# Block of sequence mixers, attention, gated recurrence and MLPs over 256 tokens

A Trainium2 kernel in Tile, and a series of changes to it. Each change is traced through the code, then its result is given.

The kernel runs four mixer phases and MLPs over 256 tokens of width 1024, with weights loaded in units of `[P, D]`. `split_w` turns each unit into a high part `wH` on ScalarE and a low part `wL` on VectorE or Pool, and each projection adds three matmul products in PSUM. `units` is a generator that splits up to `ahead` units beyond the one it yields, so tiles rotate through the few slots of their tag. While the code is traced, `start` and `spend` interleave Python generators such as `compress` with the projections according to a model clock. In the second phase `manual_schedule(engines=PE_ORDER)` keeps the tensor engine in that traced order, and Tile orders everything else by data and slot releases.

## The inputs

The reference program's inputs, by name, type and shape:

~~~text
x: float32 [1, 256, 1024]
c: float32 [1, 1024]
rel_bias: float32 [32, 16]
ada_w: float32 [2, 1024, 3072]
ada_b: float32 [2, 3072]
norm_g: float32 [2, 1024]
a_in_w: float32 [1, 1024, 4112]
a_conv_w: float32 [1, 4, 3072]
a_A_log: float32 [1, 8]
a_dt_bias: float32 [1, 8]
a_onorm_g: float32 [1, 128]
a_out_w: float32 [1, 1024, 1024]
kv_norm_g: float32 [1024]
kv_w: float32 [1024, 768]
cmp_pos_k: float32 [32, 64]
cmp_pos_v: float32 [32, 64]
cmp_k_w1: float32 [2048, 256]
cmp_k_w2: float32 [256, 64]
cmp_v_w1: float32 [2048, 256]
cmp_v_w2: float32 [256, 64]
b_in_w: float32 [1, 1024, 4144]
b_out_w: float32 [1, 1024, 1024]
final_g: float32 [1024]
norm_mix_2: float32 [2, 1024]
norm_mlp_2: float32 [2, 1024]
mlp_w1_2: float32 [2, 1024, 4096]
mlp_w2_2: float32 [2, 4096, 1024]
sb_w_qkv_2: float32 [1, 1024, 3072]
sb_w_o_2: float32 [1, 1024, 1024]
rg_w_in_2: float32 [1, 1024, 2048]
rg_conv_w_2: float32 [1, 4, 1024]
rg_conv_b_2: float32 [1, 1024]
rg_w_a_2: float32 [1, 16, 64, 64]
rg_b_a_2: float32 [1, 1024]
rg_w_x_2: float32 [1, 16, 64, 64]
rg_b_x_2: float32 [1, 1024]
rg_lambda_2: float32 [1, 1024]
rg_w_o_2: float32 [1, 1024, 1024]
norm_final_2: float32 [1024]
~~~

## The kernel

This version passes the check below. Parts that the changes do not touch are left out, as marked.

~~~python
import math
from contextlib import ExitStack
import numpy as np
import concourse.bass as bass
import concourse.tile as tile
from concourse import mybir
from concourse._compat import with_exitstack
F32 = mybir.dt.float32
F32R = mybir.dt.float32r
AF = mybir.ActivationFunctionType
OP = mybir.AluOpType
PSUM = bass.MemoryType.PSUM
DRAM = bass.MemoryType.DRAM
P = 128
T = 256
NB = 8
D = 1024
BIG = 1e30
EPS = 1e-6
NC = 15
_V = {}
def _vec_layout():
    at = 0
    for name, n in [
        ("ada_b0", 24), ("ada_b1", 24), ("norm_g0", 8), ("norm_g1", 8), ("kv_g", 8), ("final_g", 8),
        ("mix0", 8), ("mix1", 8), ("mlp0", 8), ("mlp1", 8), ("norm_final", 8), ("aconv", 96), ("rconv", 32),
        ("rconv_b", 8), ("rb_a", 8), ("rb_x", 8), ("lam", 8), ("onorm", 1), ("pos_k", 16), ("pos_v", 16),
        ("dt", 1), ("alog", 1),
    ]:
        _V[name] = (at, n)
        at += n
    return at
NV = _vec_layout()
_C = {}
def _const_layout():
    at = 0
    for name, n in [
        ("ident", 128), ("dmask", 128), ("lvl", 512), ("lv0", 32), ("bd32", 128), ("idp", 32), ("sel127", 128),
        ("flip", 128), ("rowmask", 1), ("sbmask", 384), ("lrev", 128),
    ]:
        _C[name] = (at, n)
        at += n
    return at
NCST = _const_layout()
def _consts():
    c = np.zeros((P, NCST), np.float32)
    def put(name, a):
        at, n = _C[name]
        c[:, at:at + n] = np.asarray(a, np.float32).reshape(P, n)
# ... lines 50 to 71 left out
def _bias_consts():
# ... lines 73 to 79 left out
    for k in range(384):
        if d[k] >= 0:
            c[b[k], k] = 1.0
        else:
            c[32:, k] = BIG
    return c
@with_exitstack
def block_kernel(ctx, tc, I, out, stop=None):
    nc = tc.nc
    pe, act, dve, pool, sync = nc.tensor, nc.scalar, nc.vector, nc.gpsimd, nc.sync
    cst = ctx.enter_context(tc.tile_pool(name="cst", bufs=1))
    wp = ctx.enter_context(tc.tile_pool(name="wp", bufs=4))
    xp = ctx.enter_context(tc.tile_pool(name="xp", bufs=2))
    sp = ctx.enter_context(tc.tile_pool(name="sp", bufs=2))
    psm = ctx.enter_context(tc.tile_pool(name="psm", bufs=2, space=PSUM))
    psd = ctx.enter_context(tc.tile_pool(name="psd", bufs=6, space=PSUM))
    dram = ctx.enter_context(tc.tile_pool(name="dram", bufs=1, space=DRAM))
    vec = cst.tile([P, NV], F32, name="vec")
    sync.dma_start(vec, I["vecs"])
    cc = cst.tile([P, NCST - 512], F32, name="cc")
    ones = cst.tile([P, P], F32, name="ones")
    pool.memset(ones, 1.0)
    def V(name, i=None):
        at, n = _V[name]
        return vec[:, at:at + n] if i is None else vec[:, at + i:at + i + 1]
    def C(name, a=0, n=None):
        at, m = _C[name]
        return cc[:, at + a:at + (m if n is None else a + n)]
    ident = C("ident")
    def bank():
        return psd.tile([P, 512], F32, name="bk")
    def load(name, u, p=None):
        raw = p.tile([P, D], F32, name="raw") if p else wp.tile([P, D], F32, name="raw", bufs=6)
        sync.dma_start(raw, I[name][u])
        return raw
    def split_w(raw_u, eng=None, p=wp, b=4):
        H = p.tile([P, 1024], F32R, name="wH", bufs=b)
        L = p.tile([P, 1024], F32R, name="wL", bufs=b)
        act.activation(H, raw_u, AF.Copy)
        (eng or dve).tensor_tensor(L, raw_u, H, OP.subtract)
        return H, L
    def units(name, us, on_pool=lambda u: False, ahead=1, raw=(), first=(), **k):
        yield from first[:-ahead]
        q = list(first[-ahead:])
        for i, u in enumerate(us):
            q.append(split_w(raw[i] if i < len(raw) else load(name, u), pool if on_pool(u) else dve, **k))
            if len(q) > ahead:
                yield q.pop(0)
        yield from q
    PE_ORDER = {mybir.EngineType.PE}
    early = []
    def ahead_of(name=None, us=()):
        if name:
            early.append([split_w(load(name, u), pool, wx) for u in us])
    clock = [0.0]
    queue = []
    def start(gen, wait=0.0):
        queue.append([clock[0] + wait, gen])
    def later(wait, cost, fn):
        def gen():
            fn()
            yield cost, None
        start(gen(), wait)
    def spend(cost):
        clock[0] += cost
        while queue:
            e = min(queue, key=lambda e: e[0])
            if e[0] > clock[0]:
                break
            cost, wait = next(e[1], (0.0, None))
            clock[0] += cost
            if wait is None:
                queue.remove(e)
            else:
                e[0] = clock[0] + wait
    def drain():
        while queue:
            spend(0.1)
    def proj(ps, W, X):
        for k in range(NB):
            proj_k(ps, W, X, k)
            spend(0.327)
    def proj_many(pss, Ws, X):
        for k in range(NB):
            for ps, W in zip(pss, Ws):
                proj_k(ps, W, X, k)
    def proj_k(ps, W, X, k, fresh=True, last=True):
        h, l = [w[:, k * P:(k + 1) * P] for w in W]
        xH, xL = X[0][k], X[1][k]
        pe.matmul(ps, h, xH, start=fresh and k == 0, stop=False)
        pe.matmul(ps, h, xL, start=False, stop=False)
        pe.matmul(ps, l, xH, start=False, stop=last and k == NB - 1)
    def split_x(x, k, g=None, tag="x"):
        H = xp.tile([P, T], F32R, name=f"{tag}H{k}")
        L = xp.tile([P, T], F32R, name=f"{tag}L{k}")
        if g is None:
            act.activation(H, x, AF.Copy)
            dve.tensor_tensor(L, x, H, OP.subtract)
        else:
            act.activation(H, x, AF.Copy, scale=g)
            dve.scalar_tensor_tensor(L, x, g, H, OP.mult, OP.subtract)
        return H, L
    def split_all(xs, g=None, tag="x"):
        r = [split_x(x, k, None if g is None else g(k), tag) for k, x in enumerate(xs)]
        return [a for a, _ in r], [b for _, b in r]
    def add_split(X, x, k, g=None):
        for a, b in zip(X, split_x(x, k, g)):
            a.append(b)
    def proj_t(ps, Ws, X, t, nk, n, u0=0, pin=False):
        for u, (H, L) in enumerate(Ws):
            for i in range(nk):
                k = (u0 + u) * nk + i
                h, l = H[:, i * n:(i + 1) * n], L[:, i * n:(i + 1) * n]
                s = slice(t * P, (t + 1) * P)
                first = pe.matmul(ps, X[0][k][:, s], h, start=(k == 0), stop=False)
                if pin and u + i == 0:
                    tc.keep_in_program_order(first)
                pe.matmul(ps, X[1][k][:, s], h, start=False, stop=False)
                pe.matmul(ps, X[0][k][:, s], l, start=False, stop=(k == NB - 1))
    class OutProj:
        def __init__(self, name, n=NB, on_pool=lambda u: False):
            self.u, self.n, self.k = units(name, range(n), on_pool), n, 0
            self.acc = None
        def step(self, y):
            if self.acc is None:
                self.acc = [p.tile([P, 512], F32, name=m).rearrange("p (a t) -> p a t", a=2)
                            for p, m in ((psm, "mm"), (psm, "mm"), (psd, "bk"), (psd, "bk"))]
            H, L = next(self.u)
            yH, yL = y
            end = self.k == self.n - 1
            for n in range(NB):
                o = self.acc[n // 2][:, n % 2, :]
                s = slice(n * P, (n + 1) * P)
                pe.matmul(o, H[:, s], yH, start=self.k == 0 and n % 2 == 0, stop=False)
                pe.matmul(o, H[:, s], yL, start=False, stop=False)
                pe.matmul(o, L[:, s], yH, start=False, stop=end and n % 2 == 1)
                spend(0.327)
            self.k += 1
        def out(self, n):
            return self.acc[n // 2][:, n % 2, :]
    def rsqrt(y, x, tag):
        n = int(np.prod(x.shape[1:]))
        t = sp.tile([P, 2, 16], F32, name=tag + "n")
        hx, t = t[:x.shape[0], 0, :n], t[:x.shape[0], 1, :n]
        if len(x.shape) == 3:
            hx, t = [v.rearrange("p (a b) -> p a b", a=x.shape[1]) for v in (hx, t)]
        i32 = mybir.dt.int32
# ... lines 227 to 229 left out
        for _ in range(3):
            if n <= 2:
# ... lines 232 to 234 left out
                for i in range(n):
                    c = slice(i, i + 1)
                    dve.scalar_tensor_tensor(y[:, c], t[:, c], 1.5, y[:, c], OP.add, OP.mult)
            else:
                dve.tensor_tensor(t, y, y, OP.mult)
                dve.tensor_tensor(t, t, hx, OP.mult)
                dve.scalar_tensor_tensor(y, t, 1.5, y, OP.add, OP.mult)
    def row_of(ps, col):
        return pe.transpose(ps, col.to_broadcast([P, P]), ident)
    class Stats:
        def __init__(self, n=1):
            self.ps = bank()[:, 0:2 * n].rearrange("p (t n) -> p t n", t=2)
            self.acc = []
        def square(self, x, k, g=1.0):
            s = xp.tile([P, T], F32, name=f"h{k}", bufs=1)
            act.activation(s, x, AF.Square, scale=g)
            if k:
                pool.tensor_tensor(self.acc[-1], self.acc[-1], s, OP.add)
            else:
                self.acc.append(s)
        def squares(self, xs, g=None):
            for k, x in enumerate(xs):
                self.square(x, k, g(k) if g else 1.0)
        def add(self, x, k):
            s = xp.tile([P, T], F32, name=f"h{k}", bufs=1)
            act.activation(s, x, AF.Square)
            for t in range(2):
                pe.matmul(self.ps[:, t, :], s[:, t * P:(t + 1) * P], ones[:, 0:1], start=k == 0 and t == 0, stop=k == NB - 1 and t == 1)
        def sums(self):
            for i, sq in enumerate(self.acc):
                for t in range(2):
                    pe.matmul(self.ps[:, t, i:i + 1], sq[:, t * P:(t + 1) * P], ones[:, 0:1], start=True, stop=True)
        def rstd_cols(self, tag):
            ms = sp.tile([P, 2], F32, name="ms")
            dve.tensor_scalar(ms, self.ps[:, :, 0], 1.0 / D, EPS, OP.mult, OP.add)
            rc = sp.tile([P, 2], F32, name=tag + "c")
            rsqrt(rc, ms, "ms")
            return rc
        def rstd(self, tag):
            rc = self.rstd_cols(tag)
            return rows_of(rc, tag), rc
    def rows_of(rc, tag):
        ps = psd.tile([P, T], F32, name="bk")
        for t in range(2):
            tc.keep_in_program_order(row_of(ps[:, t * P:(t + 1) * P], rc[:, t:t + 1]))
        r = sp.tile([P, T], F32, name=tag)
        act.activation(r, ps, AF.Copy)
        return r
    def lockstep(lanes, n=1):
        for _ in range(n):
            for l in list(lanes):
                if next(l, 1) == 1:
                    lanes.remove(l)
    def finish(xs):
        for k in range(NB):
            sync.dma_start(out[:, k, :], xs[k])
    def table(name):
        tc.keep_in_program_order(act.preload_act_table_set(name))
    table("natural_log_exp_and_others")
    crow = wp.tile([P, D], F32, name="raw", bufs=6)
    sync.dma_start(crow, I["c"].partition_broadcast(P))
    sil = cst.tile([P, D], F32, name="sil")
# ... lines 297 to 299 left out
    mods = [cst.tile([P, 24], F32, name=f"mod{l}") for l in range(2)]
    def ada(l, u, p=None):
        raw = load("ada", 24 * l + u, p)
        dve.tensor_tensor_reduce(out=raw, in0=raw, in1=sil, scale=1.0, scalar=V(f"ada_b{l}", u), op0=OP.mult, op1=OP.add,
                                 accum_out=mods[l][:, u:u + 1])
    def scale_(l, k):
        return mods[l][:, 2 * k:2 * k + 1]
    def shift_(l, k):
        return mods[l][:, 2 * k + 1:2 * k + 2]
    def gate_(l, k):
        return mods[l][:, 16 + k:17 + k]
    with ExitStack() as ph:
        ph.enter_context(tc.manual_schedule(engines={mybir.EngineType.PE, mybir.EngineType.SP}))
        dp = ph.enter_context(tc.tile_pool(name="dp", bufs=1))
        gs = dp.tile([P, NB], F32, name="gs")
        gb = dp.tile([P, NB], F32, name="gb")
        wba = dp.tile([P, NB, 64], F32, name="wba")
        with tc.tile_pool(name="ap", bufs=7) as ap:
            sync.dma_start(cc[:, 0:P], I["consts"][:, 0:P])
            x = []
            xa = xp.tile([P, NB, T], F32, name="r", bufs=1)
# ... lines 321 to 325 left out
            X = [], []
            for k in range(NB):
# ... lines 328 to 341 left out
                hk = xp.tile([P, T], F32, name=f"h{k}", bufs=1)
# ... lines 343 to 356 left out
        dq = ph.enter_context(tc.tile_pool(name="dq", bufs=2))
        coef = dp.tile([64, 1], F32, name="coef")
        lg = dp.tile([64, T], F32, name="lg")
        t1 = dp.tile([64, T], F32, name="lgt")
# ... lines 361 to 374 left out
        gcd = dram.tile([8, T], F32, name="gcd")
        sync.dma_start(gcd, lg[ar, :])
        E = dp.tile([P, 8, 2, P], F32, name="E")
        sync.dma_start(E, bass.AP(tensor=gcd[:].tensor, offset=gcd[:].offset, ap=[[0, P], [T, 8], [1, T]]))
        cb = dp.tile([P, 2, 64], F32, name="cb")
        gc = cb[:, :, 32:40]
        ngc = dp.tile([P, 2, 8], F32, name="ngc")
        eg = dp.tile([P, 8], F32, name="eg")
        egl = dp.tile([P, 8], F32, name="egl")
        fac = dp.tile([P, 2, 4, 2, 2], F32, name="fac")
        beta = dp.tile([P, 2, 8], F32, name="beta")
        pool.memset(fac, 128.0 ** -0.5)
        def decay():
            pcb = psd.tile([P, 2, 64], F32, name="bk")
# ... lines 389 to 397 left out
            pgl = psd.tile([P, 8], F32, name="bk")
# ... lines 399 to 403 left out
        awc = dp.tile([P, 96], F32, name="awc")
        dve.tensor_scalar(awc, V("aconv"), 0.5, None, OP.mult)
        ong = dp.tile([P, 1], F32, name="ong")
        dve.tensor_scalar(ong, V("onorm"), 0.5, None, OP.mult)
        qkv = {}
        oh = dp.tile([P, 4, 4], F32, name="oh")
# ... lines 410 to 413 left out
        def qkv_block(pr, i):
# ... lines 415 to 417 left out
            else:
                ps = psm.tile([P, T], F32, name="mm")
                proj(ps, next(wu), X)
            y = dq.tile([P, T], F32, name="cv", bufs=3)
# ... lines 422 to 425 left out
            f = dq.tile([P, T], F32, name=f"qkv{i}", bufs=4 if i in (2, 3) else 2)
# ... lines 427 to 430 left out
            if i < 4:
                sq = dq.tile([P, T], F32, name="sq", bufs=3)
                act.activation(sq, f, AF.Square)
                def sums():
                    if i == 0:
                        prow[pr] = bank()
                    pe.matmul(prow[pr][0:4, 0:T], oh[:, i], sq, start=i == 0, stop=i == 3)
                    if i == 3:
                        start(prepare(pr, pr % 2), 0.5)
# ... lines 440 to 444 left out
        def prepare(pr, lane):
# ... lines 446 to 448 left out
            col = dq.tile([P, 4, 2, 4], F32, name=f"col{lane}")
            rr, rf, xs = col[:, 0], col[:, 1], col[:, 2]
            nr = dq.tile([P, T], F32, name="sq", bufs=3)[0:4]
# ... lines 452 to 468 left out
            ma = dq.tile([P, 2, 2, 2, P], F32, name=f"ma{lane}")
            kq = dq.tile([P, 2, 2, 2, P], F32, name="kq", bufs=1)
# ... lines 471 to 480 left out
            rv = dq.tile([P, 2, 3, P], F32, name=f"rv{lane}")
# ... lines 482 to 497 left out
            q1 = dq.tile([P, 2, P], F32, name=f"q1{lane}")
# ... lines 499 to 502 left out
        def four(a):
            return a.unsqueeze(1).to_broadcast([P, 4, 32])
        def delta(pr, lane):
# ... lines 506 to 508 left out
            mb = dq.tile([P, 4, P], F32, name=f"mb{lane}", bufs=1)
            dve.tensor_tensor(mb, ma[:, :, :, 0, :].rearrange("p h c t -> p (h c) t"),
                              C("bd32").unsqueeze(1).to_broadcast([P, 4, P]), OP.mult)
            uc = dq.tile([P, 2, 4, 32], F32, name=f"qs{lane}", bufs=1)
# ... lines 513 to 519 left out
            for n in range(1, 5):
# ... lines 521 to 523 left out
                z = dq.tile([P, 4, 4, 32], F32, name=f"z{lane}", bufs=1)
# ... lines 525 to 538 left out
            z = dq.tile([P, 4, 64], F32, name=f"vn0{lane}", bufs=1)[:, :, 0:32]
            for o in od:
                act.activation(z[o], pz[o], AF.Copy)
            u = dq.tile([P, 4, P], F32, name=f"mb{lane}", bufs=1)
            ti = dq.tile([P, 4, 64], F32, name=f"S{lane}", bufs=1)[0:64]
# ... lines 544 to 560 left out
            w = dq.tile([P, 4, 64], F32, name=f"qs{lane}", bufs=1)
# ... lines 562 to 570 left out
            vn0 = dq.tile([P, 2, P], F32, name=f"vn0{lane}", bufs=1)
# ... lines 572 to 576 left out
            S = dq.tile([P, 2, P], F32, name=f"S{lane}", bufs=1)
# ... lines 578 to 584 left out
            r1 = dq.tile([P, 2, P], F32, name=f"z{lane}", bufs=1)
# ... lines 586 to 591 left out
            qs = dq.tile([P, 2, P], F32, name=f"qs{lane}", bufs=1)
# ... lines 593 to 598 left out
            vn1 = dq.tile([P, 2, P], F32, name=f"S{lane}", bufs=1)
# ... lines 600 to 606 left out
            o = dq.tile([P, 2, 3, P], F32, name=f"rv{lane}")[:, :, 0:2]
            ss = dq.tile([P, 2, 2, 2], F32, name=f"ss{lane}")
            act.activation(o[:, 0], po[:, 0], AF.Copy)
            dve.tensor_tensor(o[:, 1], po[:, 1], qs, OP.add)
            for c in range(2):
                for h2 in range(2):
                    act.activation(sp.tile([P, T], F32, name="sq")[:, 0:P], o[:, c, h2, :], AF.Square, accum_out=ss[:, 0, c, h2:h2 + 1])
# ... lines 614 to 625 left out
            oT = dq.tile([P, 2, T], F32, name=f"ma{lane}")
# ... lines 627 to 630 left out
        def z_block(hd):
            ps = psm.tile([P, T], F32, name="mm")
            proj(ps, next(wu), X)
            e = xp.tile([P, T], F32, name=f"h{hd}", bufs=1)
            act.activation(e, ps, AF.Tanh, scale=0.5)
            dve.scalar_tensor_tensor(e, e, 1.0, ps, OP.add, OP.mult)
            return e
        sz = []
        for pr in range(4):
            for i in range(6):
                qkv_block(pr, i)
                if pr == 0 and i < 2:
                    sz.append(z_block(i))
            if pr < 2:
                start(delta(pr, pr % 2))
        ys = []
        op = OutProj("a_out", on_pool=lambda u: True)
        def y_split():
            hd = len(ys)
            if hd < len(sz) and o_all[hd // 2] is not None:
                y = dq.tile([P, T], F32, name="cv", bufs=3)
                dve.tensor_tensor(y, o_all[hd // 2][:, hd % 2, :], sz[hd], OP.mult)
                ys.append(split_x(y, hd, ong))
        for hd in range(2, 8):
            sz.append(z_block(hd))
            y_split()
        for hd in range(8):
            while len(ys) <= hd:
                spend(0.1)
                y_split()
# ... lines 661 to 668 left out
        S = [], []
# ... lines 670 to 675 left out
    with ExitStack() as ph:
        np_ = ph.enter_context(tc.tile_pool(name="np", bufs=1))
        cs = ExitStack()
        cp = cs.enter_context(tc.tile_pool(name="cp", bufs=1))
        bc = cp.tile([48, 384], F32, name="bc")
        sync.dma_start(bc[0:32], I["bias_c"][0:32])
        rbm = cp.tile([16, 384], F32, name="rbm")
        sync.dma_start(rbm, I["bias_c"][32:48])
        rb = cp.tile([32, 16], F32, name="rb")
# ... lines 685 to 688 left out
        bd = dram.tile([16, 384], F32, name="bd")
        sync.dma_start(bd, rbm)
        Bn = np_.tile([P, 16, T], F32, name="Bn")
        for a in range(0, 16, 4):
            src = bd[a:a + 4, :]
            sync.dma_start(Bn[:, a:a + 4, :], bass.AP(tensor=src.tensor, offset=src.offset,
                                                      ap=[[1, P], [384, 4], [1, T]]))
        ku = units("kv_b", range(4), on_pool=lambda u: True)
        kps = [bank()[:, 0:T] for _ in range(4)]
        for i in (0, 2):
            proj_many(kps[i:i + 2], [next(ku), next(ku)], S)
            if i == 0:
                st.sums()
# ... lines 702 to 705 left out
        VV = np_.tile([P, 2, T], F32, name="VV")
        vu = list(units("kv_v", range(2), on_pool=lambda u: True))
        vps = [psm.tile([P, T], F32, name="mm") for _ in range(2)]
        rs, rc = st.rstd("rs")
        for t in range(2):
            proj_t(vps[t], vu, S, t, 4, T, pin=True)
        gs = np_.tile([P, NB], F32, name="gs")
        h = []
        X = [], []
        for k in range(NB):
            hk = xp.tile([P, T], F32, name=f"h{k}", bufs=1)
# ... lines 717 to 719 left out
            add_split(X, hk, k)
            h.append(hk)
        for t in range(2):
            act.activation(VV[:, t, :], vps[t], AF.Copy, scale=rc[:, t:t + 1])
        KK = cp.tile([P, 2, T], F32, name="KK")
# ... lines 725 to 727 left out
        def stack_k(x, name):
            H = [np_.tile(list(x.shape), F32R, name=f"{name}{g}") for g in range(2)]
            L = np_.tile(list(x.shape), F32R, name=f"{name}L")
            for g in range(2):
                act.activation(H[g][half[g]], x[half[g]], AF.Copy)
                act.activation(H[g][half[1 - g]], x[half[g]], AF.Copy)
                dve.tensor_tensor(L[half[g]], x[half[g]], H[g][half[g]], OP.subtract)
            return H, L
        def score(ps, q, g, k):
            pe.matmul(ps, q, k[0], start=True, stop=False)
            pe.matmul(ps, q[half[g]], k[1], start=False, stop=True)
        KH, KL = stack_k(KK, "KK")
        tk = [cp.tile([P, 2, T], F32, name=f"tk{i}") for i in range(2)]
# ... lines 741 to 744 left out
                dve.tensor_tensor(tk[i][64:128, g, 0:T - 1], kps[i][r, 1:], rs[r, 1:], OP.mult)
        kc = cp.tile([P, 16], F32, name="kc")
        pool.memset(kc, 0.0)
        vc = np_.tile([16, P], F32, name="vc")
        w2 = np_.tile([P, 2, 2, 64], F32, name="w2")
        sync.dma_start(w2, I["cmp_w2"])
        cu = units("cmp_w1", range(8), on_pool=lambda u: u%2==0, ahead=2, p=cp, b=3)
        def compress(i):
            blk = cp.tile([P, 16, 2, 16], F32, name="blk")
            pool.memset(blk, 0.0)
            for g in range(2):
                tv = tk[i][:, g, :].rearrange("p (c i w) -> p i c w", i=8, w=2)
                for a in range(2):
                    pos = V("pos_v" if i else "pos_k")[:, 8 * a:8 * a + 8]
                    pool.tensor_tensor(blk[:, 8 * a:8 * a + 8, g, 0:NC], tv[:, :, a:a + NC, 0],
                                       pos.unsqueeze(2).to_broadcast([P, 8, NC]), OP.add)
            blk = blk.rearrange("p m g c -> p m (g c)")
            b2 = cp.tile([P, 16, 2, 32], F32R, name=f"b2")
            act.activation(b2[:, :, 0], blk, AF.Copy)
            dve.tensor_tensor(b2[:, :, 1], blk, b2[:, :, 0], OP.subtract)
            ps = bank()[0:64, 0:T]
            for u in range(4):
                H, L = next(cu)
                for m in range(4):
                    c = slice(m * T, m * T + T)
                    def high(**k):
                        pe.matmul(ps, b2[:, 4 * u + m].rearrange("p a c -> p (a c)"), H[:, c], **k)
                    if u + m == 0:
                        high(start=True, stop=False)
                    pe.matmul(ps[0:32], b2[:, 4 * u + m, 0], L[:, c], start=False, stop=False)
                    if u + m > 0:
                        high(start=False, stop=u + m == 6)
                yield 0.86, 2.0
            if i == 0:
                start(compress(1))
            hd = cp.tile([32, T], F32, name="hd")
            act.activation(hd, ps[32:64], AF.Copy)
            dve.tensor_tensor(hd, hd, ps[0:32], OP.add)
            ht = cp.tile([32, T], F32, name="ht")
            act.activation(ht, hd, AF.Tanh, scale=0.5)
            dve.scalar_tensor_tensor(ht, ht, 1.0, hd, OP.add, OP.mult)
            yield 0.0, 2.2
            pht = bank().rearrange("p (a t) -> p a t", a=2)
            for hh in range(2):
                pe.transpose(pht[:, hh, 0:32], ht[:, hh * P:hh * P + P], ident[0:32, 0:32])
            hs = cp.tile([P, 2, 32], F32, name="hs")
            act.activation(hs, pht[:, :, 0:32], AF.Copy)
            yield 0.2, 0.6
            pc = bank()
            for g in range(2):
                for hh in range(2):
                    b = hs[:, hh, g * 16:g * 16 + NC]
                    if i == 0:
                        pe.matmul(pc[64 * g:64 * g + 64, 0:NC], w2[:, 0, hh, :], b, start=(hh == 0), stop=(hh == 1))
                    else:
                        pe.matmul(pc[0:NC, 64 * g:64 * g + 64], b, w2[:, 1, hh, :], start=(hh == 0), stop=(hh == 1))
            if i == 0:
                act.activation(kc[:, 0:NC], pc[:, 0:NC], AF.Copy, scale=0.5)
                kcs.extend(stack_k(kc, "kc"))
            else:
                act.activation(vc[0:NC], pc[0:NC, 0:P], AF.Copy, scale=0.5)
            yield 0.9, None
        wg = cp.tile([P, NB, 48], F32, name="wg")
        sync.dma_start(wg, I["w_gate"])
        G = np_.tile([P, 2, 3, 16], F32, name="G")
        def gates():
            pg = bank()
            for t in range(2):
                for k in range(NB):
                    pe.matmul(pg[:, 48 * t:48 * t + 48], h[k][:, t * P:(t + 1) * P], wg[:, k, :],
                              start=(k == 0), stop=(k == NB - 1))
            gr = cp.tile([P, 96], F32, name="gr")
            act.activation(gr, pg[:, 0:96], AF.Copy)
            yield 3.4, 0.6
            pg = bank()
            pe.matmul(pg[:, 0:96], C("flip"), gr, start=True, stop=True)
            act.activation(G.rearrange("p t b h -> p (t b h)"), pg[:, 0:96], AF.Tanh, scale=0.5)
            dve.tensor_scalar(G, G, 1.0, 0.25, OP.add, OP.mult)
            dve.tensor_scalar(G[:, 0, 0, :], G[:, 0, 0, :], C("rowmask"), None, OP.mult)
            yield 0.2, None
        kcs = []
        seq = list(range(5))
        for j in range(NB):
            seq.extend(range(8 + 3 * j, 11 + 3 * j))
            if j < 3:
                seq.append(5 + j)
        bu = units("b_in", seq, ahead=1, on_pool=lambda u: False)
        q = []
        def query():
            j = len(q)
            ps = psm.tile([P, T], F32, name="mm")
            proj(ps, next(bu), X)
            qj = [np_.tile([P, T], F32R, name=f"q{j}{g}") for g in range(2)]
            for g in range(2):
                a, b, c = [v.rearrange("p (t x) -> p t x", t=2) for v in (qj[g][half[g]], qj[g][half[1 - g]], ps[half[g]])]
                act.activation(a, c[:, :, ::-1], AF.Copy, scale=-0.125)
                dve.scalar_tensor_tensor(b, c[:, :, ::-1], -0.125, a, OP.mult, OP.subtract)
            q.append(qj)
        ph.enter_context(tc.manual_schedule(engines=PE_ORDER))
        start(compress(0), 2)
        for j in range(5):
            query()
            if j == 2:
                start(gates(), 0.0)
        drain()
        cs.close()
        nq = ph.enter_context(tc.tile_pool(name="nq", bufs=2))
        y_all = [None] * NB
        flip = C("flip")
        def heads(j):
            N0 = nq.tile([P, 2, 288], F32, name="N0")
            N1 = nq.tile([P, 2, 512], F32, name="N1")
            st = nq.tile([P, 2, 2, 2, 3], F32, name="st")
            mn, sm = st[:, 0], st[:, 1]
            Pv = []
            for g in range(2):
# ... lines 861 to 867 left out
                B = Bn[:, hd, :]
# ... lines 869 to 873 left out
                ]
                Pv.append(pv)
                for t in range(2):
                    for b in range(3):
# ... lines 878 to 887 left out
            for g in range(2):
                for t in range(2):
                    for b in range(3):
                        n = Pv[g][t][b][0]
                        (dve if t else pool).tensor_scalar(n, n, sm[:, g, t, b:b + 1], None, OP.mult)
            yield 1.1, 9
            pts = []
            for g in range(2):
                pt = nq.tile([P, 2, 384], F32, name="pt")
                pc_ = nq.tile([16, T], F32, name="pc")
                for b in range(2):
# ... lines 899 to 904 left out
                    if b == 0:
                        act.activation(pt[:, b, :], tb[:, 0:384], AF.Copy)
                    else:
                        dve.tensor_copy(pt[:, b, :], tb[:, 0:384])
                    act.activation(pc_[0:n, b * P:b * P + P], tb[0:n, 384:512], AF.Copy)
                pts.append((pt, pc_))
                yield 0.9, 0.8
            oA, oB = bank().rearrange("p (a t) -> p a t", a=2), bank()
            for g in range(2):
                r = slice(64 * g, 64 * g + 64)
                pt, pc_ = pts[g]
                for b in range(2):
                    v0, v1 = VV[:, 0, b * P + 64 * g:b * P + 64 * g + 64], VV[:, 1, b * P + 64 * g:b * P + 64 * g + 64]
                    pe.matmul(oA[r, b, 0:P], v0, pt[:, b, 0:P], start=True, stop=True)
                    pe.matmul(oA[r, b, P:T], v0, pt[:, b, P:T], start=True, stop=False)
                    pe.matmul(oA[r, b, P:T], v1, pt[:, b, T:], start=False, stop=True)
                pe.matmul(oB[r, 0:P], vc[0:7, r], pc_[0:7, 0:P], start=True, stop=True)
                pe.matmul(oB[r, P:T], vc[0:NC, r], pc_[0:NC, P:T], start=True, stop=True)
                if g == 0:
                    yield 1.1, 0.6
            y = nq.tile([P, T], F32, name="y")
            t1 = nq.tile([P, T], F32, name="yt")
            dve.tensor_tensor(y, oA[:, 0, :], sz[j][1], OP.mult)
            dve.tensor_tensor(t1, oA[:, 1, :], sz[j][2], OP.mult)
            pool.tensor_tensor(y, y, t1, OP.add)
            dve.tensor_tensor(t1, oB[:, 0:T], sz[j][0], OP.mult)
            pool.tensor_tensor(y, y, t1, OP.add)
            y_all[j] = split_x(y, j)
            yield 1.1, None
        sz = []
        for j in range(NB):
            start(heads(j))
            zz = []
            for b in range(3):
                ps = psm.tile([P, T], F32, name="mm")
                proj(ps, next(bu), X)
                e = nq.tile([P, T], F32, name=f"sz{b}")
                act.activation(e, ps, AF.Tanh, scale=0.5)
                dve.scalar_tensor_tensor(e, e, 1.0, ps, OP.add, OP.mult)
                zz.append(e)
                if b == 2:
                    sz.append(zz)
            if j < 3:
                query()
            ada(1, 16 + j)
        op = OutProj("b_out")
        while op.k < 8:
            while y_all[op.k] is None:
                spend(0.1)
# ... lines 954 to 956 left out
        fg = np_.tile([P, NB], F32, name="fg")
        dve.tensor_tensor(fg, V("final_g"), V("mix0"), OP.mult)
        S = [], []
        for k in range(NB):
            dve.scalar_tensor_tensor(x[k], op.out(k), gate_(1, k), x[k], OP.mult, OP.add)
            add_split(S, x[k], k, fg[:, k:k + 1])
            st.square(x[k], k)
        st.squares(x, lambda k: V("final_g", k))
    if stop == "B":
        return finish(x)
    wx = ctx.enter_context(tc.tile_pool(name="wx", bufs=4))
    with ExitStack() as ph:
        np_ = ph.enter_context(tc.tile_pool(name="bp", bufs=1))
        nq = ph.enter_context(tc.tile_pool(name="bq", bufs=2))
        cm = np_.tile([P, 512], F32, name="cm")
        sync.dma_start(cm, I["consts"][:, NCST - 512:])
        sbmask, lrev = cm[:, 0:384], cm[:, 384:]
        VV = np_.tile([P, 2, D], F32, name="VV")
        vps = []
        for c in range(2):
            ps = [bank() if c else psm.tile([P, 512], F32, name="mm") for _ in range(2)]
            for u, W in enumerate(units("sb_v", range(4 * c, 4 * c + 4))):
                for t in range(2):
                    proj_t(ps[t], [W], S, t, 2, 512, u)
            vps.append(ps)
            if c == 0:
                st.sums()
        nn = sp.tile([P, 4, 2], F32, name="nn")
# ... lines 985 to 1000 left out
        y_all = [None] * NB
        su = units("sb_qk", range(16))
        table("natural_log_exp_and_others")
        sp8 = cst.tile([P, 2, NB], F32, name="sp8")
# ... lines 1005 to 1010 left out
        def sb_heads(j, q, k):
            zm = nq.tile([P, 2, 384], F32, name="zm")
            sf = nq.tile([P, 2, 384], F32, name="sf")
# ... lines 1014 to 1025 left out
            for g in range(2):
                rb_ = bank()
                pe.matmul(rb_[:, 0:384], lrev, sf[:, g, :], start=True, stop=False)
                pe.matmul(rb_[:, P:T], ones, sf[:, g, T:], start=False, stop=True)
                dve.tensor_tensor(zm[:, g, :], zm[:, g, :], rb_[:, 0:384], OP.subtract)
            act.activation(zm, zm, AF.Exp)
            yield
            ob = bank()
            for g in range(2):
# ... lines 1035 to 1037 left out
                pe.matmul(ob[r, 0:P], v0, zm[:, g, 0:P], start=True, stop=True)
                pe.matmul(ob[r, P:T], v0, zm[:, g, P:T], start=True, stop=False)
                pe.matmul(ob[r, P:T], v1, zm[:, g, T:], start=False, stop=True)
            y_all[j] = split_x(ob[:, 0:T], j)
        lanes = []
        for j in range(NB):
            qk = []
            for i in range(2):
                ps = psm.tile([P, T], F32, name="mm")
                proj(ps, next(su), S)
                f = nq.tile([P, T], F32, name=f"qk{i}", bufs=3)
                dve.scalar_tensor_tensor(f, ps, 1.0 if i else 0.125, rs, OP.mult, OP.mult)
                qk.append(f)
                lockstep(lanes, 1)
            lanes.append(sb_heads(j, *qk))
        ahead_of("mlp1_0", range(4))
        op = OutProj("sb_o")
# ... lines 1055 to 1061 left out
        S = [], []
# ... lines 1063 to 1068 left out
    def mlp(l, S, st, g_next, *then):
        nf = 32
        with tc.tile_pool(name=f"mp{l}", bufs=2) as mp, tc.manual_schedule(engines=PE_ORDER):
            w1u = units(f"mlp1_{l}", range(4, nf), first=early.pop())
            ps = [bank()[:, 0:T] for _ in range(3)]
            proj_many(ps, [next(w1u) for _ in range(3)], S)
            st.sums()
            rc = st.rstd_cols("rs")
            ps.append(bank()[:, 0:T])
            proj(ps[3], next(w1u), S)
            r = rows_of(rc, "rs")
            op = OutProj(f"mlp2_{l}", nf)
            us = []
            def square(ps):
                re = mp.tile([P, T], F32, name="re")
                u = mp.tile([P, T], F32, name="u")
                dve.tensor_tensor(re, ps, r, OP.mult)
                dve.scalar_tensor_tensor(u, re, 0.0, re, OP.max, OP.mult)
                uH = mp.tile([P, T], F32R, name="uH", bufs=6)
                uL = mp.tile([P, T], F32R, name="uL", bufs=6)
                act.activation(uH, u, AF.Copy)
                dve.tensor_tensor(uL, u, uH, OP.subtract)
                us.append((uH, uL))
            for f in range(4, nf):
                p = bank()[:, 0:T]
                proj(p, next(w1u), S)
                if f == 4:
                    for q in ps:
                        square(q)
                op.step(us.pop(0))
                square(p)
                if f == nf - 6:
                    ahead_of(*then)
            for u in us:
                op.step(u)
            st = Stats()
            S = [], []
            for k in range(NB):
                dve.tensor_tensor(x[k], op.out(k), x[k], OP.add)
                if g_next:
                    add_split(S, x[k], k, V(g_next, k))
                else:
                    st.add(x[k], k)
            if g_next:
# ... lines 1113 to 1117 left out
    with ExitStack() as ph:
        np_ = ph.enter_context(tc.tile_pool(name="rp", bufs=1))
        nq = ph.enter_context(tc.tile_pool(name="rq", bufs=2))
        bdw = [np_.tile([P, NB, P], F32, name=f"bd{i}") for i in range(2)]
        for i in range(2):
            sync.dma_start(bdw[i], I["rg_bd"][i])
        hb = np_.tile([P, 2, NB], F32, name="hb")
# ... lines 1125 to 1136 left out
        def evacuate(ps):
            xr = nq.tile([P, T], F32, name="xr", bufs=6)
            dve.tensor_tensor(xr, ps, rs, OP.mult)
            return xr
        def recurrent(k, xr, wait):
            at = _V["rconv"][0] + k
            w = [vec[:, at + 8 * t:at + 8 * t + 1] for t in range(4)]
            xc = nq.tile([P, T], F32, name="xc", bufs=4)
# ... lines 1145 to 1147 left out
            def gates():
                pr = bank().rearrange("p (a t) -> p a t", a=2)
                ri = nq.tile([P, 2, T], F32, name="ri")
                for a in range(2):
                    pe.matmul(pr[:, a, :], bdw[a][:, k, :], xc, start=True, stop=True)
                for a in range(2):
                    act.activation(ri[:, a, :], pr[:, a, :], AF.Tanh, bias=hb[:, a, k:k + 1], scale=0.5)
                wv = nq.tile([P, T], F32, name="wv")
                a_ = np_.tile([P, T], F32, name=f"a{k}")
                dve.tensor_scalar(wv, ri[:, 0, :], 1.0, sp8[:, 1, k:k + 1], OP.add, OP.mult)
                act.activation(a_, wv, AF.Exp, scale=-1.0)
                act.activation(wv, wv, AF.Tanh)
                m_ = np_.tile([P, T], F32, name=f"m{k}")
                last[0] = act.activation(m_, a_, AF.Square)
                dve.scalar_tensor_tensor(m_, m_, 1.0, wv, OP.add, OP.mult)
                b_ = np_.tile([P, T], F32, name=f"b{k}")
                dve.scalar_tensor_tensor(b_, ri[:, 1, :], 1.0, xc, OP.add, OP.mult)
                bt[k] = a_, m_, b_
            later(wait, 0.87, gates)
        def scan(k):
            a_, m_, b_ = bt[k]
            with tc.issue_after(last[0].ins):
                last[0] = act.activation(m_, m_, AF.Sqrt, scale=0.0625)
            dve.tensor_tensor(b_, b_, m_, OP.mult)
            dve.tensor_tensor_scan(b_, a_, b_, 0.0, OP.mult, OP.add)
        def gelu(k, u):
            t1 = nq.tile([P, T], F32, name="t1")
            act.activation(t1, u, AF.Square)
            dve.tensor_scalar(t1, t1, 0.044715, 1.0, OP.mult, OP.add)
            dve.tensor_tensor(t1, t1, u, OP.mult)
            with tc.issue_after(last[0].ins):
                act.activation(t1, t1, AF.Tanh, scale=math.sqrt(2.0 / math.pi))
            dve.scalar_tensor_tensor(u, t1, 1.0, u, OP.add, OP.mult)
            b_ = bt[k][2]
            dve.tensor_tensor(u, b_, u, OP.mult)
            y_all[k] = split_x(u, k)
        last = [None]
        xrs = [evacuate(p) for p in first]
        for k in range(4, NB):
            ps = psm.tile([P, T], F32, name="mm")
# ... lines 1188 to 1194 left out
        for k in range(NB):
            ps = psm.tile([P, T], F32, name="mm")
# ... lines 1197 to 1209 left out
        S = [], []
# ... lines 1211 to 1226 left out
def _pack_b(w):
    k, n = w.shape
    return w.reshape(k // P, P, n // P, P).transpose(2, 1, 0, 3).reshape(n // P, P, k)
def _fm(v):
    return np.asarray(v).reshape(-1, P).T
def pack(inp):
    g = {k: np.asarray(v) for k, v in inp.items()}
    A = {}
    A["x"] = g["x"][0].T.reshape(NB, P, T).transpose(1, 0, 2)
    vecs = np.zeros((P, NV), np.float32)
    def put(name, a):
        at, n = _V[name]
        vecs[:a.shape[0], at:at + n] = a
# ... lines 1240 to 1278 left out
    def pack_t(w, kb):
        n = D // kb
        w = w.reshape(NB // kb, kb, P, w.shape[1] // n, n).transpose(3, 0, 2, 1, 4)
        return w.reshape(-1, P, D)
# ... lines 1283 to 1315 left out
def kernel(**inputs):
    import concourse.bacc as bacc
    from concourse.bass_utils import run_bass_kernel_spmd
    arrays = pack(inputs)
    nc = bacc.Bacc("TRN2", target_bir_lowering=False, num_devices=1)
    I = {k: nc.dram_tensor(k, a.shape, mybir.dt.from_np(a.dtype), kind="ExternalInput").ap() for k, a in arrays.items()}
    out = nc.dram_tensor("out", (P, NB, T), F32, kind="ExternalOutput").ap()
    with tile.TileContext(nc, schedule_with_timeline_sim=True) as tc:
        block_kernel(tc, I, out)
    r = run_bass_kernel_spmd(nc, [arrays], core_ids=[0])
    y = r.results[0]["out"]
    return np.ascontiguousarray(y.transpose(1, 0, 2).reshape(D, T).T).reshape(1, T, D)
~~~

## The check

Each version is built for the chip and then run in the instruction-level simulator with its race detector on. The run must end, and the outputs must be finite and agree with the reference within bounds. A version can fail by a data race (a PSUM bank conflict among them), a semaphore race, a deadlock, NaN or inf, wrong values, a read of memory that it has not written, or a refusal by the build. The simulator fills memory that was never written with NaN and refuses most reads of bytes that still belong to an earlier tile. Tile gives a tile its slot at its first write; tiles of one tag take their slots in the order in which the code first writes them, while other ready work may be reordered; a deadlock over slots is found when the kernel is built.

## Change 1, to the kernel above

~~~diff
--- before.py
+++ after.py
@@ -759,12 +759,11 @@
                     pool.tensor_tensor(blk[:, 8 * a:8 * a + 8, g, 0:NC], tv[:, :, a:a + NC, 0],
                                        pos.unsqueeze(2).to_broadcast([P, 8, NC]), OP.add)
             blk = blk.rearrange("p m g c -> p m (g c)")
-            b2 = cp.tile([P, 16, 2, 32], F32R, name=f"b2")
+            b2 = cp.tile([P, 16, 2, 32], F32R, name="b2", bufs=2)
             act.activation(b2[:, :, 0], blk, AF.Copy)
             dve.tensor_tensor(b2[:, :, 1], blk, b2[:, :, 0], OP.subtract)
             ps = bank()[0:64, 0:T]
-            for u in range(4):
-                H, L = next(cu)
+            for u, (H, L) in enumerate(units("cmp_w1", range(4 * i, 4 * i + 4), on_pool=lambda u: u%2==0)):
                 for m in range(4):
                     c = slice(m * T, m * T + T)
                     def high(**k):
~~~

The change gives b2 two slots and has each compress call draw its four cmp_w1 units from its own units generator, with the default wp pool, four slots and ahead=1, leaving cu unused. Two things are to be checked: whether the wH and wL slots of wp suffice for bu and compress together in tensor-engine program order, and whether each compress call gets its own four cmp_w1 units in order.

`bu` has `ahead=1`, so during a query two of its units are live: the one `proj` reads and the next. A compress step adds two more, the unit it reads and the one after. That makes four tiles for `wH` and four for `wL`, and each tag has four slots in wp (`b=4`). A further split reuses a compress unit or a query unit whose matmuls were already emitted, so every release lies earlier in tensor-engine order than the matmul that needs the slot. compress(1) starts behind the loop of compress(0), so no third stream draws on the tag.

`range(4 * i, 4 * i + 4)` is 0 to 3, then 4 to 7. The generator yields its first unit after splitting two and finishes with `yield from q`, so `enumerate` pairs u = 0 to 3 with the units in order and `b2[:, 4 * u + m]` meets its own weights. The body of `cu` is never entered, so its 24 KiB of cp tiles disappear while b2 gains 4 KiB.

Verdict: it passes the check.

Result: the version passed the check.

## Change 2, to the kernel above

~~~diff
--- before.py
+++ after.py
@@ -748,7 +748,6 @@
         vc = np_.tile([16, P], F32, name="vc")
         w2 = np_.tile([P, 2, 2, 64], F32, name="w2")
         sync.dma_start(w2, I["cmp_w2"])
-        cu = units("cmp_w1", range(8), on_pool=lambda u: u%2==0, ahead=2, p=cp, b=3)
         def compress(i):
             blk = cp.tile([P, 16, 2, 16], F32, name="blk")
             pool.memset(blk, 0.0)
@@ -763,8 +762,7 @@
             act.activation(b2[:, :, 0], blk, AF.Copy)
             dve.tensor_tensor(b2[:, :, 1], blk, b2[:, :, 0], OP.subtract)
             ps = bank()[0:64, 0:T]
-            for u in range(4):
-                H, L = next(cu)
+            for u, (H, L) in enumerate(units("cmp_w1", range(4 * i, 4 * i + 4), on_pool=lambda u: u%2==0, ahead=2, p=cp, b=3)):
                 for m in range(4):
                     c = slice(m * T, m * T + T)
                     def high(**k):
@@ -775,8 +773,6 @@
                     if u + m > 0:
                         high(start=False, stop=u + m == 6)
                 yield 0.86, 2.0
-            if i == 0:
-                start(compress(1))
             hd = cp.tile([32, T], F32, name="hd")
             act.activation(hd, ps[32:64], AF.Copy)
             dve.tensor_tensor(hd, hd, ps[0:32], OP.add)
@@ -823,11 +819,11 @@
             dve.tensor_scalar(G[:, 0, 0, :], G[:, 0, 0, :], C("rowmask"), None, OP.mult)
             yield 0.2, None
         kcs = []
-        seq = list(range(5))
+        seq = list(range(6))
         for j in range(NB):
             seq.extend(range(8 + 3 * j, 11 + 3 * j))
-            if j < 3:
-                seq.append(5 + j)
+            if j < 2:
+                seq.append(6 + j)
         bu = units("b_in", seq, ahead=1, on_pool=lambda u: False)
         q = []
         def query():
@@ -842,8 +838,10 @@
             q.append(qj)
         ph.enter_context(tc.manual_schedule(engines=PE_ORDER))
         start(compress(0), 2)
-        for j in range(5):
+        for j in range(6):
             query()
+            if j == 1:
+                start(compress(1))
             if j == 2:
                 start(gates(), 0.0)
         drain()
@@ -944,7 +942,7 @@
                 zz.append(e)
                 if b == 2:
                     sz.append(zz)
-            if j < 3:
+            if j < 2:
                 query()
             ada(1, 16 + j)
         op = OutProj("b_out")
~~~

The change gives each compress call its own cmp_w1 generator in cp, starts compress(1) after the second query, and moves a sixth query ahead of drain, with seq and the later queries adjusted. Two things are to be checked: whether the order of seq matches the order of the next(bu) calls, and whether compress(1) can get the slot of b2 without waiting on matmuls that come later in program order.

`seq` is now 0 to 5, then 8, 9, 10, 6, 11, 12, 13, 7, 14 and onward. Six queries take the first six, the sz loop takes three per j, and `query()` follows for j = 0 and 1. All 32 entries meet 6 + 24 + 2 calls in order.

Count the clock from `start(compress(0), 2)`. The seventh `spend(0.327)` of query 0 gives 2.289 and emits step u = 0. With 0.86 and 2.0 added, u = 1 is due at 5.149 and comes at 5.438, and u = 2 is due at 8.298. Query 1 ends at 6.952. The first spend of query 2 gives 7.279, and compress(1) emits its first matmuls there.

Those matmuls read a new b2, and b2 has one slot in cp. The old b2 holds it until u = 2 and u = 3 of compress(0) have read it. In the order kept by `PE_ORDER` these two stand behind the matmuls that wait for b2. The circle is closed.

Verdict: it deadlocks.

Result: the version deadlocked.

~~~text
DeadlockException: Deadlock detected!
Tile b2_3502 (needed by I-3503, InstActivation from kernel.py::762) is waiting for a slot of tag 'b2' (without tag= or offset=, a tile's tag is its name) of pool 'cp' (bufs=1); all of that tag's slots are held by b2_3396.
Tile wH_3514 (needed by I-3516, InstActivation from kernel.py::118) is waiting for a slot of tag 'wH' (without tag= or offset=, a tile's tag is its name) of pool 'cp' (bufs=3); all of that tag's slots are held by wH_3414, wH_3462, wH_3508.
Tile wH_3738 (needed by I-3740, InstActivation from kernel.py::118) is waiting for a slot of tag 'wH' (without tag= or offset=, a tile's tag is its name) of pool 'wp' (bufs=4); all of that tag's slots are held by wH_3438, wH_3489, wH_3592, wH_3680.
[cut]
~~~

## Change 3, to the kernel above

~~~diff
--- before.py
+++ after.py
@@ -748,7 +748,6 @@
         vc = np_.tile([16, P], F32, name="vc")
         w2 = np_.tile([P, 2, 2, 64], F32, name="w2")
         sync.dma_start(w2, I["cmp_w2"])
-        cu = units("cmp_w1", range(8), on_pool=lambda u: u%2==0, ahead=2, p=cp, b=3)
         def compress(i):
             blk = cp.tile([P, 16, 2, 16], F32, name="blk")
             pool.memset(blk, 0.0)
@@ -763,8 +762,7 @@
             act.activation(b2[:, :, 0], blk, AF.Copy)
             dve.tensor_tensor(b2[:, :, 1], blk, b2[:, :, 0], OP.subtract)
             ps = bank()[0:64, 0:T]
-            for u in range(4):
-                H, L = next(cu)
+            for u, (H, L) in enumerate(units("cmp_w1", range(4 * i, 4 * i + 4), on_pool=lambda u: u%4>1, ahead=2, p=cp, b=3)):
                 for m in range(4):
                     c = slice(m * T, m * T + T)
                     def high(**k):
~~~

The change replaces the shared cu generator with one cmp_w1 generator per compress call, still in cp with b=3 and ahead=2, and makes Pool compute wL for the last two units of each four. Two things are to be checked: whether three wH and wL slots in cp serve both compress calls in program order, and whether each call receives its own four units of cmp_w1 in order.

With `ahead=2`, the first `next` of compress(0) splits units 0, 1 and 2 and fills the three slots. The second splits unit 3 into the slot of unit 0, whose matmuls were emitted in step u = 0, and the last two come from `yield from q` without a split. `start(compress(1))` still stands behind that loop, so units 4, 5 and 6 take slots whose readers, steps u = 1 to 3 of compress(0), are earlier in tensor-engine order. Unit 7 takes the slot of unit 4 after step u = 0 of compress(1). The single slot of b2 is handed on behind the same last matmuls of compress(0).

`range(4 * i, 4 * i + 4)` gives 0 to 3 and 4 to 7, and `q.pop(0)` keeps that order, so u in `b2[:, 4 * u + m]` matches its unit. `u%4>1` selects units 2, 3, 6 and 7 for Pool. The subtraction reads `raw` and `wH` in SBUF on either engine and gives the same `wL`.

Verdict: it passes the check.

Result: the version passed the check.

## Change 4, on top of change 3

~~~diff
--- before.py
+++ after.py
@@ -762,7 +762,7 @@
             act.activation(b2[:, :, 0], blk, AF.Copy)
             dve.tensor_tensor(b2[:, :, 1], blk, b2[:, :, 0], OP.subtract)
             ps = bank()[0:64, 0:T]
-            for u, (H, L) in enumerate(units("cmp_w1", range(4 * i, 4 * i + 4), on_pool=lambda u: u%4>1, ahead=2, p=cp, b=3)):
+            for u, (H, L) in enumerate(units("cmp_w1", range(4 * i, 4 * i + 4), on_pool=lambda u: u%2==0, ahead=2, p=cp, b=3)):
                 for m in range(4):
                     c = slice(m * T, m * T + T)
                     def high(**k):
@@ -821,11 +821,11 @@
             dve.tensor_scalar(G[:, 0, 0, :], G[:, 0, 0, :], C("rowmask"), None, OP.mult)
             yield 0.2, None
         kcs = []
-        seq = list(range(5))
+        seq = list(range(6))
         for j in range(NB):
             seq.extend(range(8 + 3 * j, 11 + 3 * j))
-            if j < 3:
-                seq.append(5 + j)
+            if j < 2:
+                seq.append(6 + j)
         bu = units("b_in", seq, ahead=1, on_pool=lambda u: False)
         q = []
         def query():
@@ -840,8 +840,10 @@
             q.append(qj)
         ph.enter_context(tc.manual_schedule(engines=PE_ORDER))
         start(compress(0), 2)
-        for j in range(5):
+        for j in range(6):
             query()
+            if j == 1:
+                start(compress(1))
             if j == 2:
                 start(gates(), 0.0)
         drain()
@@ -942,7 +944,7 @@
                 zz.append(e)
                 if b == 2:
                     sz.append(zz)
-            if j < 3:
+            if j < 2:
                 query()
             ada(1, 16 + j)
         op = OutProj("b_out")
~~~

The change restores the even-unit choice for Pool, runs six queries before drain with seq adjusted, and adds a start(compress(1)) after the second query beside the one inside compress. Two things are to be checked: whether every compress run can get the slot of b2 before its matmuls in program order, and whether the wH and wL slots of cp suffice for all compress runs in flight.

The loop now runs `start(compress(1))` after query 1, with the clock at 6.952 counted from `start(compress(0), 2)`. By then compress(0) has emitted u = 0 at 2.289 and u = 1 at 5.438, and u = 2 is due at 8.298. The first spend of query 2 gives 7.279, so the u = 0 matmuls of compress(1) come first. They read a new b2 that needs the only b2 slot. The old b2 holds the slot until u = 2 and u = 3 of compress(0), which stand behind those matmuls on the tensor engine. Each waits for the other.

Units 2 and 3 are still unread in cp, so of units 4, 5 and 6 only unit 4 gets one of the three `wH` slots; unit 5 waits behind the same stopped matmuls.

The start inside compress remains, so compress(1) is traced twice. The second copy asks for the one slot of blk, held until the first copy's b2 is written. It is traced behind u = 3 of compress(0), so the stop at the first copy comes before it.

Verdict: it deadlocks.

Result: the version deadlocked.

~~~text
DeadlockException: Deadlock detected!
Tile blk_3637 (needed by I-3638, InstMemset from kernel.py::753) is waiting for a slot of tag 'blk' (without tag= or offset=, a tile's tag is its name) of pool 'cp' (bufs=1); all of that tag's slots are held by blk_3496.
Tile b2_3502 (needed by I-3503, InstActivation from kernel.py::762) is waiting for a slot of tag 'b2' (without tag= or offset=, a tile's tag is its name) of pool 'cp' (bufs=1); all of that tag's slots are held by b2_3396.
Tile wH_3514 (needed by I-3516, InstActivation from kernel.py::118) is waiting for a slot of tag 'wH' (without tag= or offset=, a tile's tag is its name) of pool 'cp' (bufs=3); all of that tag's slots are held by wH_3414, wH_3462, wH_3508.
[cut]
~~~

## Change 5, on top of change 3

~~~diff
--- before.py
+++ after.py
@@ -773,8 +773,6 @@
                     if u + m > 0:
                         high(start=False, stop=u + m == 6)
                 yield 0.86, 2.0
-            if i == 0:
-                start(compress(1))
             hd = cp.tile([32, T], F32, name="hd")
             act.activation(hd, ps[32:64], AF.Copy)
             dve.tensor_tensor(hd, hd, ps[0:32], OP.add)
@@ -842,6 +840,8 @@
         start(compress(0), 2)
         for j in range(5):
             query()
+            if j == 1:
+                start(compress(1))
             if j == 2:
                 start(gates(), 0.0)
         drain()
~~~

The change moves start(compress(1)) from the end of the matmul loop of compress(0) to the point after the second query. Two things are to be checked: whether the wH and wL slots of cp suffice for every compress generator in flight, and whether b2 of compress(0) has had its last read, in tensor-engine program order, before the matmuls of compress(1) need that slot.

After two queries compress(0) has emitted two steps. From `start(compress(0), 2)` they fall at clock 2.289 and 5.438, query 1 ends at 6.952, and u = 2 is due at 8.298. Units 2 and 3 are therefore unread in cp. compress(1) enters at the first spend of query 2, at 7.279. Its first `next` splits units 4, 5 and 6: unit 4 takes the slot of unit 1, and unit 5 finds all three `wH` slots held by units 2, 3 and 4, none of which has been read.

b2 has one slot. The u = 0 matmuls of compress(1) read the new b2, so they wait for `act.activation(b2[:, :, 0], blk, AF.Copy)`, and that write waits for the slot of the old b2. The old b2 is read again by u = 2 and u = 3 of compress(0). In the order kept by `PE_ORDER` those matmuls come after the ones that wait, so the slot is never given up. The three `wH` slots depend on the same stopped matmuls.

Verdict: it deadlocks.

Result: the version deadlocked.

~~~text
DeadlockException: Deadlock detected!
Tile wH_3514 (needed by I-3516, InstActivation from kernel.py::118) is waiting for a slot of tag 'wH' (without tag= or offset=, a tile's tag is its name) of pool 'cp' (bufs=3); all of that tag's slots are held by wH_3414, wH_3462, wH_3508.
Tile b2_3502 (needed by I-3503, InstActivation from kernel.py::762) is waiting for a slot of tag 'b2' (without tag= or offset=, a tile's tag is its name) of pool 'cp' (bufs=1); all of that tag's slots are held by b2_3396.
Tile wH_3753 (needed by I-3755, InstActivation from kernel.py::118) is waiting for a slot of tag 'wH' (without tag= or offset=, a tile's tag is its name) of pool 'wp' (bufs=4); all of that tag's slots are held by wH_3438, wH_3489, wH_3592, wH_3680.
[cut]
~~~

## Change 6, to the kernel above

~~~diff
--- before.py
+++ after.py
@@ -763,8 +763,7 @@
             act.activation(b2[:, :, 0], blk, AF.Copy)
             dve.tensor_tensor(b2[:, :, 1], blk, b2[:, :, 0], OP.subtract)
             ps = bank()[0:64, 0:T]
-            for u in range(4):
-                H, L = next(cu)
+            for u, (H, L) in enumerate(units("cmp_w1", range(4 * i, 4 * i + 4), on_pool=lambda u: u%2==0, ahead=2, p=cp, b=3)):
                 for m in range(4):
                     c = slice(m * T, m * T + T)
                     def high(**k):
~~~

The change has each compress call draw its four cmp_w1 units from its own units generator, with the same pool, slots and ahead as cu, which stays defined but unused. Two things are to be checked: whether each compress call receives the same four units in the same order as before, and whether the wH and wL slots of cp come free for compress(1) in program order.

`units` yields in the order of `us`, since it appends to q and takes `q.pop(0)`. `range(4 * i, 4 * i + 4)` is 0 to 3 for compress(0) and 4 to 7 for compress(1), the units that eight calls of `next(cu)` gave. `enumerate` counts u from 0 to 3, so `b2[:, 4 * u + m]` meets the same weights, and `u%2==0` still tests the unit number. `cu` is a generator that nothing advances, so it loads and splits nothing.

In compress(0) units 0, 1 and 2 fill the three `wH` and three `wL` slots, and unit 3 follows into the slot of unit 0 after the matmuls of step u = 0. The generator then ends with units 2 and 3 from q. `start(compress(1))` runs only when the loop is exhausted, so units 4, 5 and 6 wait on the matmuls of steps u = 1 to 3, all earlier in tensor-engine order. Unit 7 waits on step u = 0 of compress(1). The one slot of b2 passes on behind those same matmuls, so no wait points forward.

Verdict: it passes the check.

Result: the version passed the check.

## Change 7, to the kernel above

~~~diff
--- before.py
+++ after.py
@@ -823,11 +823,11 @@
             dve.tensor_scalar(G[:, 0, 0, :], G[:, 0, 0, :], C("rowmask"), None, OP.mult)
             yield 0.2, None
         kcs = []
-        seq = list(range(5))
+        seq = list(range(6))
         for j in range(NB):
             seq.extend(range(8 + 3 * j, 11 + 3 * j))
-            if j < 3:
-                seq.append(5 + j)
+            if j < 2:
+                seq.append(6 + j)
         bu = units("b_in", seq, ahead=1, on_pool=lambda u: False)
         q = []
         def query():
~~~

The change makes seq begin with six units of b_in instead of five and interleave two later units instead of three, leaving the calls of query as they were. Two things are to be checked: whether seq holds as many units as there are next(bu) calls, and whether each next(bu), in query and in the sz loop, receives the unit meant for it.

`seq` has 6 + 24 + 2 = 32 entries. The calls of `next(bu)` are five queries before `drain`, 24 in the sz loop and three queries for j < 3, also 32. The generator neither runs dry nor keeps a unit back, and no slot count changes.

The order is now 0 to 5, 8, 9, 10, 6, 11, 12, 13, 7, 14, 15, 16, 17 and onward. Five queries take 0 to 4. At j = 0 the sz loop takes 5, 8, 9 where 8, 9, 10 are meant, and `query()` takes 10 where 5 is meant. At j = 1 the loop takes 6, 11, 12 and the query takes 13. At j = 2 the loop takes 7, 14, 15 and the query takes 16. From j = 3 on, 17, 18, 19 are in place again.

Queries 5, 6 and 7 are thus projected with gate units, and `sz[0]` to `sz[2]` each begin with a query unit and carry the others one branch late. Nothing orders or checks the unit numbers, so the kernel ends with wrong output.

Verdict: it gives wrong values.

Result: the version gave wrong values.

~~~text
output 0 (1, 256, 1024): relative error 1.008e+00 (under 2e-2 is asked for); farthest at (0, 107, 1023): -15.871764183044434 for 23.483118057250977
~~~

## Change 8, on top of change 6

~~~diff
--- before.py
+++ after.py
@@ -748,7 +748,6 @@
         vc = np_.tile([16, P], F32, name="vc")
         w2 = np_.tile([P, 2, 2, 64], F32, name="w2")
         sync.dma_start(w2, I["cmp_w2"])
-        cu = units("cmp_w1", range(8), on_pool=lambda u: u%2==0, ahead=2, p=cp, b=3)
         def compress(i):
             blk = cp.tile([P, 16, 2, 16], F32, name="blk")
             pool.memset(blk, 0.0)
@@ -773,9 +772,7 @@
                     pe.matmul(ps[0:32], b2[:, 4 * u + m, 0], L[:, c], start=False, stop=False)
                     if u + m > 0:
                         high(start=False, stop=u + m == 6)
-                yield 0.86, 2.0
-            if i == 0:
-                start(compress(1))
+                yield 0.86, 1
             hd = cp.tile([32, T], F32, name="hd")
             act.activation(hd, ps[32:64], AF.Copy)
             dve.tensor_tensor(hd, hd, ps[0:32], OP.add)
@@ -843,6 +840,8 @@
         start(compress(0), 2)
         for j in range(5):
             query()
+            if j == 1:
+                start(compress(1))
             if j == 2:
                 start(gates(), 0.0)
         drain()
~~~

The change removes the unused cu, shortens the wait between the matmul steps of compress from 2.0 to 1, and starts compress(1) after the second query rather than at the end of that loop. Two things are to be checked: whether the last matmuls of compress(0) on b2 precede those of compress(1) in program order, and whether three wH and wL slots in cp serve both generators.

The wait between compress steps is now 1. Counted from `start(compress(0), 2)`, u = 0 comes at clock 2.289, u = 1 at 4.457 and u = 2 at 6.625, and u = 3 is due at 8.485. Query 1 ends at 7.812 and compress(1) is started there. The first spend of query 2 gives 8.139, which is past 7.812 but before 8.485, so the u = 0 matmuls of compress(1) precede u = 3 of compress(0).

Those matmuls read a new b2. The tag has one slot, and the old b2 keeps it until u = 3 of compress(0) has read it. On the tensor engine u = 3 stands behind the matmuls that wait for the new b2. The write of b2 waits for u = 3, u = 3 waits for compress(1), and compress(1) waits for that write: a deadlock.

In cp, unit 3 is unread and units 4 and 5 take the two free `wH` slots, so unit 6 waits too, behind the same stopped matmuls.

Verdict: it deadlocks.

Result: the version deadlocked.

~~~text
DeadlockException: Deadlock detected!
Tile b2_3510 (needed by I-3511, InstActivation from kernel.py::762) is waiting for a slot of tag 'b2' (without tag= or offset=, a tile's tag is its name) of pool 'cp' (bufs=1); all of that tag's slots are held by b2_3396.
Tile wH_3528 (needed by I-3530, InstActivation from kernel.py::118) is waiting for a slot of tag 'wH' (without tag= or offset=, a tile's tag is its name) of pool 'cp' (bufs=3); all of that tag's slots are held by wH_3453, wH_3516, wH_3522.
Tile wH_3753 (needed by I-3755, InstActivation from kernel.py::118) is waiting for a slot of tag 'wH' (without tag= or offset=, a tile's tag is its name) of pool 'wp' (bufs=4); all of that tag's slots are held by wH_3438, wH_3497, wH_3611, wH_3706.
[cut]
~~~

## Change 9, to the kernel above

~~~diff
--- before.py
+++ after.py
@@ -823,11 +823,11 @@
             dve.tensor_scalar(G[:, 0, 0, :], G[:, 0, 0, :], C("rowmask"), None, OP.mult)
             yield 0.2, None
         kcs = []
-        seq = list(range(5))
+        seq = [0, 1, 2, 3]
         for j in range(NB):
             seq.extend(range(8 + 3 * j, 11 + 3 * j))
-            if j < 3:
-                seq.append(5 + j)
+            if j < 4:
+                seq.append(4 + j)
         bu = units("b_in", seq, ahead=1, on_pool=lambda u: False)
         q = []
         def query():
~~~

The change makes seq begin with four units of b_in instead of five and interleave four later units instead of three, leaving the calls of query as they were. Two things are to be checked: whether each next(bu), in query and in the sz loop, receives the unit meant for it, and whether seq holds as many units as there are next(bu) calls.

`query()` is still called five times before `drain` and once each for j = 0, 1 and 2, while `seq` now reads 0 to 3, 8, 9, 10, 4, 11, 12, 13, 5, 14, 15, 16, 6, 17, 18, 19, 7, 20 and onward. The fifth query takes 8 where 4 is meant. At j = 0 the sz loop takes 9, 10, 4 and the query takes 11. At j = 1 they take 12, 13, 5 and 14. At j = 2 they take 15, 16, 6 and 17, and at j = 3 the loop takes 18, 19, 7. From j = 4 on, 20, 21, 22 fall in place.

The totals agree: 4 + 24 + 4 = 32 entries against 5 + 24 + 3 = 32 calls. The generator therefore never ends early, every tile is read, and no slot is left waiting.

Queries 4 to 7 are projected with units 8, 11, 14 and 17, which are gate weights. `sz[0]` to `sz[3]` end with query units and hold the rest one branch early, so the attention output is wrong.

Verdict: it gives wrong values.

Result: the version gave wrong values.

~~~text
output 0 (1, 256, 1024): relative error 1.056e+00 (under 2e-2 is asked for); farthest at (0, 65, 896): 19.261436462402344 for -15.575126647949219
~~~
